# A change to a kernel

A Trainium2 kernel in Tile. Each change is traced through the code before it is run; then its result is given, and at the end why.

## The inputs

From the reference program:

~~~python
D_MODEL = 1024
BATCH = 1
SEQ = 256
DEPTH = 2
GRID_W = 64
CTX_LEN = 256
N_HEADS_A = 4
HEAD_DIM_A = 64
V_DIM_A = 2 * HEAD_DIM_A
ATTN_WIDTH = N_HEADS_A * V_DIM_A
SSM_WIDTH = D_MODEL // 2
SSM_GROUP = 16
SSM_GROUPS = SSM_WIDTH // SSM_GROUP
SSM_STATE = 64
D_FF = 4 * D_MODEL
Q_COLS = N_HEADS_A * 2 * HEAD_DIM_A
K_COLS = N_HEADS_A * 2 * HEAD_DIM_A
V_COLS = ATTN_WIDTH
U_COLS = SSM_WIDTH
G_COLS = 2 * D_MODEL
IN_SPLITS = (Q_COLS, Q_COLS + K_COLS, Q_COLS + K_COLS + V_COLS, Q_COLS + K_COLS + V_COLS + U_COLS)
IN_COLS = Q_COLS + K_COLS + V_COLS + U_COLS + G_COLS
Q_BLOCK = 128
ROPE_BASE = 10000.0
ROPE_AXIS_DIM = HEAD_DIM_A // 2
N_FREQ = ROPE_AXIS_DIM // 2
NORM_EPS = 1e-6
kernel_name = "hybrid_diffattn_s5_dit_trunk"
_drawn_inputs = setup_inputs
def setup_inputs(seed: int = 0) -> dict:
    key = jax.random.key(seed)
    ks = iter(jax.random.split(key, 40))
    def nrm(shape, std):
        return jax.random.normal(next(ks), shape, jnp.float32) * std
    D, G, P, Hg = D_MODEL, SSM_GROUPS, SSM_STATE, SSM_GROUP
    log_lo, log_hi = math.log(1e-3), math.log(1e-1)
    return {
        "x": nrm((BATCH, SEQ, D), 1.0),
        "c": nrm((BATCH, D), 1.0),
        "ctx": nrm((BATCH, CTX_LEN, D), 1.0),
        "c_ctx": nrm((D,), 1.0),
        "ada_w": nrm((DEPTH, D, 6 * D), 0.5 * D ** -0.5),
        "ada_b": nrm((DEPTH, 6 * D), 0.02),
        "norm_g": 1.0 + nrm((DEPTH, 4, D), 0.02),
        "w_in": nrm((DEPTH, D, IN_COLS), D ** -0.5),
        "gate_b": nrm((DEPTH, G_COLS), 0.02),
        "lam_qk": nrm((DEPTH, 4, HEAD_DIM_A), 0.1),
        "subln_g": 1.0 + nrm((DEPTH, V_DIM_A), 0.02),
        "w_br_a": nrm((DEPTH, ATTN_WIDTH, D), ATTN_WIDTH ** -0.5),
        "ssm_a_re": -0.5 * jnp.exp(nrm((DEPTH, 2, G, P), 0.05)),
        "ssm_a_im": jnp.pi * jnp.arange(P, dtype=jnp.float32) + nrm((DEPTH, 2, G, P), 0.01),
        "ssm_b_re": nrm((DEPTH, 2, G, P, Hg), (2 * Hg) ** -0.5),
        "ssm_b_im": nrm((DEPTH, 2, G, P, Hg), (2 * Hg) ** -0.5),
        "ssm_c_re": nrm((DEPTH, 2, G, Hg, P), (2 * P) ** -0.5),
        "ssm_c_im": nrm((DEPTH, 2, G, Hg, P), (2 * P) ** -0.5),
        "ssm_log_dt": log_lo + (log_hi - log_lo) * jax.random.uniform(next(ks), (DEPTH, 2, G), jnp.float32),
        "ssm_d": nrm((DEPTH, SSM_WIDTH), 0.5),
        "w_glu": nrm((DEPTH, SSM_WIDTH, SSM_WIDTH), SSM_WIDTH ** -0.5),
        "b_glu": nrm((DEPTH, SSM_WIDTH), 0.02),
        "w_br_s": nrm((DEPTH, SSM_WIDTH, D), SSM_WIDTH ** -0.5),
        "w_out": nrm((DEPTH, D, D), D ** -0.5),
        "w_mlp1": nrm((DEPTH, D, D_FF), D ** -0.5),
        "b_mlp1": nrm((DEPTH, D_FF), 0.02),
        "w_mlp2": nrm((DEPTH, D_FF, D), D_FF ** -0.5),
        "b_mlp2": nrm((DEPTH, D), 0.02),
    }
def setup_inputs(seed=0):
    import zlib
    import numpy as np
    out = dict(_drawn_inputs(seed))
    spreads = {}
    factors = {'norm_g': 3.332,
     'gate_b': 8.0,
     'lam_qk': 3.576,
     'subln_g': 6.556,
     'ssm_a_re': 200.0,
     'ssm_a_im': 23.504,
     'ssm_b_re': 131.056,
     'ssm_b_im': 123.104,
     'ssm_c_re': 131.616,
     'ssm_c_im': 126.752,
     'ssm_log_dt': 81.392,
     'w_glu': 3.566,
     'b_glu': 45.636,
     'b_mlp1': 6.52,
     'b_mlp2': 29.528}
    for name, (base, spread) in spreads.items():
        noise = np.random.default_rng([zlib.crc32(name.encode()), seed]).standard_normal(out[name].shape)
        drawn = base * np.exp(spread * noise) if base else spread * noise
        out[name] = jnp.asarray(drawn.astype(out[name].dtype))
    for name, factor in factors.items():
        out[name] = (out[name] * factor).astype(out[name].dtype)
    return out
~~~

## The kernel

This version passes the check below. Parts that the changes do not touch are left out, as marked.

~~~python
import math
from contextlib import ExitStack, nullcontext
import numpy as np
import concourse.bass as bass
import concourse.tile as tile
from concourse import mybir
F32 = mybir.dt.float32
F32R = mybir.dt.float32r
BF = mybir.dt.bfloat16
I32 = mybir.dt.int32
AF = mybir.ActivationFunctionType
OP = mybir.AluOpType
AX = mybir.AxisListType
D = 1024
DEPTH = 2
GRID_W = 64
NTOK = 256
NH = 4
NG = 32
HG = 16
NSTATE = 64
T = 8
NCH = NTOK // T
EPS = 1e-6
NUNIT = 114
U_U, U_K, U_V, U_Q, U_GA, U_GLU, U_GS, U_OUT, U_MLP = 0, 4, 8, 12, 16, 28, 30, 42, 50
V_GATE, V_B1, V_BGLU, V_D, V_SUB, NVEC = 0, 16, 48, 52, 56, 57
MAGIC = 12582912.0
HP = 0
TL = True
AJ = [13, 13]
SJ = [13, 13]
PM = [6, 0, 0, 0, 4]
AV = [(0, 0, 1, 2), (0, 0, 0, 1)]
KS = [3, 3]
LOT = 1
XNE = [1, 1]
VK = [(0, 0, 0, 0), (0, 0, 2, 2)]
VQ = [(2, 2, 2, 2), (2, 2, 2, 2)]
PK = [2, 2]
SN = [24, 32]
PAB = [3, 2]
LOP = [(0, U_U + i) for i in range(4)]
def trunk(tc, I, out):
    nc = tc.nc
    ctx = ExitStack()
    with ctx:
        P = lambda name, bufs, **k: ctx.enter_context(tc.tile_pool(name=name, bufs=bufs, **k))
        const = P("const", 1)
        act = P("act", 15)
        rawp = P("raw", 4)
        wp = P("w", 4)
        xp = P("xp", 3)
        mid = P("mid", 7)
        rowp = P("row", 1)
        small = P("small", 6)
        scn = P("scn", 2)
        perl = P("perl", 2)
        chk = P("chk", 1)
        dram = P("dram", 1, space=bass.MemoryType.DRAM)
        pa_ = P("pa", PAB[0], space=bass.MemoryType.PSUM)
        pd_ = P("pd", 1, space=bass.MemoryType.PSUM)
        pb_ = P("pb", PAB[1], space=bass.MemoryType.PSUM)
        pc_ = P("pc", 2, space=bass.MemoryType.PSUM)
        V, A, G, PE, S = nc.vector, nc.scalar, nc.gpsimd, nc.tensor, nc.sync
        def shaped(t, shape):
            n = 1
            for s in shape:
                n *= s
            v = t[:, :n]
            if len(shape) == 1:
                return v
            names = "abcde"[:len(shape)]
            return v.rearrange("p (" + " ".join(names) + ") -> p " + " ".join(names),
                               **{c: s for c, s in zip(names, shape)})
        def slot(shape, dt=F32, name="a"):
            return shaped(act.tile([128, 2048], dt, name=name, tag="a"), shape)
        def m2(n=512, dt=F32, name="m"):
            return mid.tile([128, 512], dt, name=name, tag="m")[:, :n]
        def xtile(name="x"):
            return xp.tile([128, 1024], F32, name=name, tag="x")
        def bank(name="mm"):
            return pa_.tile([128, 512], F32, name=name, tag="mm")
        def bbank(name="bb"):
            return pb_.tile([128, 512], F32, name=name, tag="bb")
        def tbank(name="tr"):
            return pc_.tile([128, 512], F32, name=name, tag="tr")
        def hp(n):
            return tc.high_priority(offset=n) if n else nullcontext()
        def f(ap):
            return ap.bitcast(F32)
        def split(hi, lo, src, eng=V):
            A.activation(hi, src, AF.Copy)
            eng.tensor_tensor(lo, src, f(hi), op=OP.subtract)
        def mm3(ps, sh, sl, mh, ml, first, last):
            PE.matmul(ps, sh, mh, start=first, stop=False)
            PE.matmul(ps, sh, ml, start=False, stop=False)
            PE.matmul(ps, sl, mh, start=False, stop=last)
        order = []
        for L in range(DEPTH):
            order += [(L, i) for i in range(U_U, U_V)] + [(L, i) for i in range(U_Q, U_GA)]
            order += [(L, i) for i in range(U_V, U_Q)]
# ... lines 103 to 115 left out
            order[mo:] = [(L, i) for i in seq]
        inact = {(L, U_OUT + i) for L in range(DEPTH) for i in (0, 1, 2, 3)}
        inact |= {(L, U_MLP + 8 * g + 4 + kp) for L in range(DEPTH) for g in (6, 7) for kp in range(2)}
        ready = {}
        pos = [0]
        def prefetch(n):
            while pos[0] < len(order) and len(ready) < n:
                L, i = order[pos[0]]
                pos[0] += 1
                with hp(HP):
                    raw = rawp.tile([128, 1024], F32, name="raw", tag="raw")
                    S.dma_start(out=raw, in_=I["wts"][L, i])
                    if (L, i) in inact:
                        both = slot([2, 1024], F32R, name="wact")
                        hi, lo = both[:, 0], both[:, 1]
                    else:
                        hi = wp.tile([128, 1024], F32R, name="whi", tag="whi")
                        lo = wp.tile([128, 1024], F32R, name="wlo", tag="wlo")
                    split(hi, lo, raw, G if (L, i) in LOP else V)
                ready[L, i] = (hi, lo)
        def unit(L, i, ahead=2):
            prefetch(1)
            assert (L, i) in ready, ((L, i), list(ready))
            u = ready.pop((L, i))
            prefetch(ahead)
            return u
        def uview(u, a):
            return [t.rearrange("p (a c) -> p a c", a=a) for t in u]
        cc = const.tile([128, 8, 2], F32, name="cc")
        S.dma_start(out=cc, in_=I["cc"])
        ident = const.tile([128, 128], F32, name="ident")
        rope = const.tile([128, 2, 256], F32, name="rope")
        vecs = [perl.tile([128, NVEC], F32, name="vec") for L in range(DEPTH)]
        junk = const.tile([128, 512], BF, name="junk")
        def sumsq(src, ss):
            A.activation(junk[:, :src.shape[-1]], src, AF.Square, accum_out=ss)
        def rsq(v, n):
            R = small.tile([128, 6, 4], F32, name="rsq")
# ... lines 154 to 167 left out
        def rms2(srcs):
            ss = small.tile([128, 4], F32, name="ss", tag="ss")
            sumsq(srcs[0], ss[:, 0:1])
            V.tensor_scalar(ss[:, 2:3], ss[:, 0:1], 1.0 / D, EPS, op0=OP.mult, op1=OP.add)
            sumsq(srcs[1], ss[:, 1:2])
            V.scalar_tensor_tensor(ss[:, 3:4], ss[:, 1:2], 1.0 / D, ss[:, 2:3], op0=OP.mult, op1=OP.add)
            return rsq(ss[:, 3:4], 1)
        cs = const.tile([128, 8, 32], F32, name="cs")
        V.memset(cs, 0.0)
        th = small.tile([128, 8, 2], F32, name="thc")
        A.activation(th, cc, AF.Tanh, scale=0.5)
        V.tensor_scalar(th, th, 0.5, 0.5, op0=OP.mult, op1=OP.add)
        V.tensor_tensor(cs[:, :, 0:2], cc, th, op=OP.mult)
        mods, ggd = {}, {}
        def rowld(L, g):
            ab = m2(name="ab")
            gr = m2(name="gr")
            S.dma_start(out=ab, in_=I["adab"][L, :, g])
            S.dma_start(out=gr, in_=I["grow"][L, :, g])
            return ab, gr
        def ada_gen(L, g):
            ps = pd_.tile([128, 512], F32, name="ada")
            ab = None
            if (L, g) == (0, 0):
                ab, gr = rowld(L, g)
            for k in range(8):
                if (L, g) == (0, 0) and k < 6:
                    full = slot([2, 1024], name="adaw")
                    S.dma_start(out=full.rearrange("p j c -> p (j c)"), in_=I["ada_w"][L, k * 128:(k + 1) * 128, 0:2048])
                for jp in range(2):
                    if (L, g) == (0, 0) and k < 6:
                        raw = full[:, jp]
                    else:
                        raw = rawp.tile([128, 1024], F32, name="raw", tag="raw")
                        S.dma_start(out=raw, in_=I["ada_w"][L, k * 128:(k + 1) * 128,
                                                           g * 2048 + jp * 1024:g * 2048 + (jp + 1) * 1024])
                    for jj in range(2):
                        j = 2 * jp + jj
                        PE.matmul(ps[32 * j:32 * j + 32, :], cs[:, k, :], raw[:, jj * 512:(jj + 1) * 512],
                                  start=(k == 0), stop=(k == 7))
                yield
            if ab is None:
                ab, gr = rowld(L, g)
            R = rowp.tile([128, 512], F32, name="row", tag="row")
            V.tensor_tensor(R, ps, ab, op=OP.add)
            lo, hi = slice(0, 64), slice(64, 128)
            if g == 0:
                V.scalar_tensor_tensor(R[hi], R[hi], 1.0, gr[hi], op0=OP.add, op1=OP.mult)
            elif g == 1:
                V.tensor_tensor(R[lo], R[lo], gr[lo], op=OP.mult)
            else:
                V.scalar_tensor_tensor(R[lo], R[lo], 1.0, gr[lo], op0=OP.add, op1=OP.mult)
                V.tensor_tensor(R[hi], R[hi], gr[hi], op=OP.mult)
            pt = ps
            for cb in range(4):
                PE.transpose(pt[:, cb * 128:(cb + 1) * 128], R[:, cb * 128:(cb + 1) * 128], ident)
            mt = perl.tile([128, 4, 4, 2], F32, name=f"mod{g}")
            V.tensor_copy(mt, pt.rearrange("p (cb j w) -> p j cb w", cb=4, j=4)[:, :, :, 0:2])
            mods[L, g] = mt.rearrange("p j cb v -> p (j cb) v")
            if g:
                dd = dram.tile([2, 1024], F32, name=f"ggd{L}_{g}")
                j0 = 0 if g == 1 else 2
                for j in range(2):
                    r = 32 * (j0 + j)
                    S.dma_start(out=dd[:, j * 512:(j + 1) * 512], in_=R[r:r + 2])
                ggd[L, g] = dd
            yield
        def gate_rep(L, which, vs):
            gg = slot([2, 1024], name="gg")
            d = ggd[L, 1 + which]
            nv = len(vs)
            S.dma_start(out=gg[:, 0:nv].rearrange("p v c -> p (v c)"),
                        in_=d[0:nv].rearrange("v c -> (v c)")[None, :].to_broadcast([128, nv * 1024]))
            return gg
        ssmt = {}
        def vt(n, eng, o, a, b, op):
            eng.tensor_tensor(o, a, b, op=op)
        def ssm_params(L):
# ... lines 246 to 251 left out
            def new():
                cnt[0] += 1
                return q[:, cnt[0] - 1]
            def ts(o, a, s1, s2, o0, o1):
                V.tensor_scalar(o, a, s1, s2, op0=o0, op1=o1)
            def stt(o, a, s, b, o0, o1):
                V.scalar_tensor_tensor(o, a, s, b, op0=o0, op1=o1)
            def tt(o, a, b, op):
                V.tensor_tensor(o, a, b, op=op)
            MU, AD, SU = OP.mult, OP.add, OP.subtract
# ... lines 262 to 264 left out
            def exp_(x, e, em1):
# ... lines 266 to 275 left out
                stt(e, t3, 1.0, s, AD, MU)
                if em1 is not None:
                    tt(t4, t3, s, MU)
                    ts(em1, s, -1.0, None, AD, OP.bypass)
# ... lines 280 to 286 left out
            exp_(a, ea, em1)
            yield
            c1 = 6.28125
            c2 = float(np.round((2 * math.pi - c1) * 2 ** 21) / 2 ** 21)
            c3 = 2 * math.pi - c1 - c2
            ts(t0, phi, 1.0 / (2 * math.pi), MAGIC, MU, AD)
# ... lines 293 to 308 left out
            stt(cm, sn, -2.0, sn, MU, MU)
            yield
            Lri = tb[:, 960:1536].rearrange("p (r k g) -> p r k g", r=2, k=9)
            Lr, Li = Lri[:, 0], Lri[:, 1]
# ... lines 313 to 332 left out
            for n in (1, 2, 4):
# ... lines 334 to 338 left out
                yr, yi = Lr[:, n + 1:2 * n + 1], Li[:, n + 1:2 * n + 1]
                tt(w, xr, br, MU)
                tt(w2, xi, bi, MU)
                tt(yr, w, w2, SU)
                tt(w, xr, bi, MU)
                tt(w2, xi, br, MU)
                tt(yi, w, w2, AD)
# ... lines 346 to 351 left out
            ar = perl.tile([128, 2, 2, 32], F32, name="ar")
# ... lines 353 to 359 left out
            ssmt[L]["et"] = [dram.tile([128, 8, 2, 128], F32, name=f"et{L}_{c}") for c in range(4)]
            ssmt[L]["cl"] = [dram.tile([128, 8, 2, 128], F32, name=f"cl{L}_{c}") for c in range(4)]
            ssmt[L]["kd"] = dram.tile([16, 32, 240], F32, name=f"kd{L}")
            yield
        def cmul(o, pr, pi, br, bi, n, engs, sign, shape):
            t = xtile("cm").rearrange("p (g s h) -> p g s h", g=shape[0], s=shape[1])
            e1, e2, e3 = engs
            e1.tensor_tensor(o, pr, br, op=OP.mult)
            e2.tensor_tensor(t, pi, bi, op=OP.mult)
            e3.tensor_tensor(o, o, t, op=sign)
        def ssm_chunk(L, c):
# ... lines 371 to 373 left out
            b2 = chk.tile([128, 2, 9, 16], F32, name="b2")
            b3 = chk.tile([128, 2, 8, 16], F32, name="b3")
            V.memset(b2[:, :, 8], 0.0)
            sh = [128, 8, 16]
            def bcast(a):
                return a[:, g8][:, :, None].to_broadcast(sh)
            t = m2(128, name="t").rearrange("p (g h) -> p g h", g=8)
            wr, wi, lr, li = (bcast(z[n]) for n in ("wr", "wi", "lr", "li"))
# ... lines 382 to 394 left out
            E = slot([2, 8, 128], name="E")
            pcg = z["pc"][:, :, :, g8]
            full = [128, 8, 8, 16]
            def pw(r, rev):
                a = pcg[:, r]
                if rev:
                    a = a[:, ::-1]
                return a.rearrange("p s g -> p g s")[:, :, :, None].to_broadcast(full)
            def hb(a):
                return a[:, :, None, :].to_broadcast(full)
            Ev = E.rearrange("p r g (s h) -> p r g s h", s=8)
            cmul(Ev[:, 0], pw(0, True), pw(1, True), hb(b3[:, 0]), hb(b3[:, 1]), 0, (V, V, V), OP.add, (8, 8))
            yield
            cmul(Ev[:, 1], pw(0, True), pw(1, True), hb(b3[:, 1]), hb(b3[:, 0]), 0, (G, G, V), OP.subtract, (8, 8))
            yield
            C = slot([8, 2, 128], name="CL")
            Cv = C.rearrange("p g r (s h) -> p g r s h", s=8)
            cmul(Cv[:, :, 0], pw(0, False), pw(1, False), hb(cch[:, 0]), hb(cch[:, 1]), 0, (V, V, V), OP.subtract, (8, 8))
            yield
            cmul(Cv[:, :, 1], pw(0, False), pw(1, False), hb(cch[:, 1]), hb(cch[:, 0]), 0, (G, G, V), OP.add, (8, 8))
            S.dma_start(out=z["cl"][c], in_=C)
            yield
            ET = slot([8, 2, 128], name="ET")
            for gp in range(4):
                pt = tbank("ett")
                for gi in range(2):
                    for r in range(2):
                        o = (gi * 2 + r) * 128
                        PE.transpose(pt[:, o:o + 128], E[:, r, 2 * gp + gi, :], ident)
                A.activation(ET[:, 2 * gp:2 * gp + 2].rearrange("p g r s -> p (g r s)"), pt, AF.Copy)
            S.dma_start(out=z["et"][c], in_=ET)
            yield
            pks = [tbank("kf"), tbank("kb")]
            b2f = b2.rearrange("p r g h -> p r (g h)")
            for d in range(2):
                ro = slice(64 * d, 64 * d + 64)
                for gi in range(8):
                    j, g2 = gi % 4, gi // 4
                    o = pks[d][32 * j:32 * j + 32, g2 * 128:(g2 + 1) * 128]
                    for r in range(2):
                        PE.matmul(o, b2f[ro, r, gi * 16:gi * 16 + 32], C[ro, gi, r, :],
                                  start=(r == 0), stop=(r == 1), tile_position=(64 * d, 32 * j))
            kt = m2(480, name="kt").rearrange("p (g n) -> p g n", g=2)
            pf, pb_ = (p[:, 0:256].rearrange("p (g n) -> p g n", g=2) for p in pks)
            V.tensor_copy(kt[:, :, 0:128], pb_)
            V.tensor_tensor(kt[:, :, 112:128], kt[:, :, 112:128], pf[:, :, 0:16], op=OP.add)
            V.tensor_copy(kt[:, :, 128:240], pf[:, :, 16:128])
            for j in range(4):
                S.dma_start(out=z["kd"][:, 8 * c + j:8 * c + j + 5:4], in_=kt[32 * j:32 * j + 16])
            z["done", c] = True
            yield
        def hstore(nt, name):
            per = 2048 // nt
            tl = [slot([per, nt], F32R, name=name) for _ in range(8 // per)]
            def get(k, n=1):
                t = tl[k // per]
                return t[:, k % per:k % per + n] if n > 1 else t[:, k % per]
            return get
        def norm_r(xt):
            return rms2([xt[:, 0:512], xt[:, 512:1024]])
        def norm_t(pt, xn, q):
            for j in range(4):
                PE.transpose(pt[:, j * 128:(j + 1) * 128], xn[:, (4 * q + j) * 128:(4 * q + j + 1) * 128], ident)
        def norm_e(pt, q, v, modA, modS, hh, hl, col, eng=V):
            hf = m2(name="hf")
            for j in range(4):
                k = 4 * q + j
                sl = slice(j * 128, (j + 1) * 128)
                if j % 2:
                    A.activation(hf[:, sl], pt[:, sl], AF.Identity, scale=modA[:, k, v:v + 1],
                                 bias=modS[:, k, v:v + 1])
                else:
                    V.tensor_scalar(hf[:, sl], pt[:, sl], modA[:, k, v:v + 1], modS[:, k, v:v + 1],
                                    op0=OP.mult, op1=OP.add)
            hf3 = hf.rearrange("p (j t) -> p j t", j=4)
            split(hh(4 * q, 4)[:, :, col:col + 128], hl(4 * q, 4)[:, :, col:col + 128], hf3, eng)
        def tail(n, load, mm, evac, gg, store, norm, ks):
            late = None
            for t in range(n):
# ... lines 474 to 476 left out
                ss = small.tile([128, 4], F32, name="ss", tag="ss")
                g2, v = gg(t)
                def first(half, ps):
                    src[half] = evac(t, half, ps)
                    sumsq(src[half], ss[:, half:half + 1])
                    if half == 0:
                        V.tensor_scalar(ss[:, 2:3], ss[:, 0:1], 1.0 / D, EPS, op0=OP.mult, op1=OP.add)
                    else:
                        V.scalar_tensor_tensor(ss[:, 3:4], ss[:, 1:2], 1.0 / D, ss[:, 2:3], op0=OP.mult, op1=OP.add)
                    rt[half] = m2(name="rt")
                    RTE[0 if evac is keep else 1][half].tensor_tensor(
                        rt[half], src[half], g2[:, v, half * 512:(half + 1) * 512], op=OP.mult)
                ps0 = (bank, bbank)[0]("mo")
# ... lines 490 to 492 left out
                mm(t, 1, ps1, range(ks))
                if late is not None:
                    late()
                mm(t, 1, ps1, range(ks, 8))
# ... lines 497 to 501 left out
                S.dma_start(out=store(t), in_=x)
                if norm is None:
                    continue
                modA, modS, hh, hl, col = norm(t)
                r = norm_r(x)
                xn = slot([1024], name="xn")
                for q in range(2):
                    if XNE[q]:
                        A.activation(xn[:, q * 512:q * 512 + 512], x[:, q * 512:q * 512 + 512], AF.Copy, scale=r)
                    else:
                        V.tensor_scalar(xn[:, q * 512:q * 512 + 512], x[:, q * 512:q * 512 + 512], r, None, op0=OP.mult)
                def late(xn=xn, v=v, t=t, modA=modA, modS=modS, hh=hh, hl=hl, col=col):
                    for q in range(2):
                        pt = tbank("ht")
                        for j in range(4):
                            PE.transpose(pt[:, j * 128:(j + 1) * 128], xn[:, (4 * q + j) * 128:(4 * q + j + 1) * 128],
                                         ident)
                        norm_e(pt, q, v, modA, modS, hh, hl, col, G if t < n - LOT else V)
            if late is not None:
                late()
        def keep(t, half, ps):
            return ps
        RTE = [[V, V], [G, G]]
        bgq = []
        def pump(n=1):
            for _ in range(n):
                while bgq:
                    try:
                        next(bgq[0])
                        break
                    except StopIteration:
                        bgq.pop(0)
                else:
                    return
        def run(g):
            for _ in g:
                pass
        def step(g, n):
            for _ in range(n):
                if next(g, "end") == "end":
                    return
        xs = [I["x"][t * 128:(t + 1) * 128] for t in range(4)]
        par = ssm_params(0)
        step(par, 1)
        ag = ada_gen(0, 0)
        step(ag, 2)
        S.dma_start(out=ident, in_=I["ident"])
        for c in range(4):
            bgq.append(ssm_chunk(0, c))
        xt, xr = [], []
        for t in range(4):
            if t % 2 == 0:
                xx = slot([2, 1024], name="x0")
            x = xx[:, t % 2]
            S.dma_start(out=x, in_=xs[t])
            xt.append(x)
            step(ag, 1)
        run(par)
        for t in range(4):
            r = norm_r(xt[t])
            A.activation(xt[t], xt[t], AF.Copy, scale=r)
        step(ag, 2)
        pump(PM[0])
        pre = []
        for t in range(2):
            for q in range(2):
                pt = (bank, bbank)[(2 * t + q) % 2]("ht")
                norm_t(pt, xt[t], q)
                pre.append(pt)
        run(ag)
        hh, hl = hstore(512, "hh"), hstore(512, "hl")
        prefetch(1)
        for t in range(4):
            for q in range(2):
                if t < 2:
                    pt = pre[2 * t + q]
                else:
                    pt = tbank("ht")
                    norm_t(pt, xt[t], q)
                norm_e(pt, q, 1 if t < 2 else 0, mods[0, 0][:, 8:16], mods[0, 0][:, 0:8], hh, hl, t * 128)
            prefetch(1 + t)
            pump(PM[1 + t])
        for L in range(DEPTH):
            S.dma_start(out=vecs[L], in_=I["vec"][L])
        S.dma_start(out=rope, in_=I["rope"])
        for L in range(DEPTH):
            last = L == DEPTH - 1
            li = 0.8 - 0.6 * math.exp(-0.3 * L)
            vec = vecs[L]
            z = ssmt[L]
            tiles = [2, 3] if last else [0, 1, 2, 3]
            ntl = len(tiles)
            nt = 256 if last else 512
            t0 = tiles[0]
            lc0 = 256 if last else 0
            if last:
                hh, hl = hh1, hl1
            hv = perl.tile([128, 21], F32, name="hv")
            V.tensor_scalar(hv[:, 0:16], vec[:, V_GATE:V_GATE + 16], 0.5, None, op0=OP.mult)
            V.tensor_scalar(hv[:, 16:20], vec[:, V_BGLU:V_BGLU + 4], 0.5, None, op0=OP.mult)
            V.tensor_scalar(hv[:, 20:21], vec[:, V_SUB:V_SUB + 1], 1.0 - li, None, op0=OP.mult)
            lq = m2(256, name="lamqk")
            S.dma_start(out=lq, in_=I["lamqk"][L:L + 1].to_broadcast([128, 256]))
            lq = lq.rearrange("p (a d) -> p a d", a=4)
            ls = small.tile([128, 4], F32, name="ls", tag="ss")
            lj = m2(128, name="lj").rearrange("p (a d) -> p a d", a=2)
            V.tensor_tensor(lj, lq[:, 0:4:2], lq[:, 1:4:2], op=OP.mult)
            V.tensor_reduce(ls[:, 0:2], lj, axis=AX.X, op=OP.add)
            A.activation(ls[:, 0:2], ls[:, 0:2], AF.Exp)
            V.tensor_tensor(ls[:, 2:3], ls[:, 1:2], ls[:, 0:1], op=OP.subtract)
            nlam = perl.tile([128, 1], F32, name="nlam")
            V.tensor_scalar(nlam, ls[:, 2:3], -li, None, op0=OP.add)
            def proj(u, mh, ml, c0, n, kn=8, b=0, name="pj", ps=None, bk=bank, o0=0):
                if ps is None:
                    ps = bk(name)
                wh, wl = uview(u, 8)
                for k in range(kn):
                    mm3(ps[:, o0:o0 + n], wh[:, b * kn + k], wl[:, b * kn + k], mh(k)[:, c0:c0 + n],
                        ml(k)[:, c0:c0 + n], k == 0, k == kn - 1)
                return ps
            def halves(units, mh, ml, name):
                us = [unit(L, i, 4 - len(units)) for i in units]
                pss = [(bbank if i >= PAB[0] else bank)(name) for i in range(len(units))]
                for c0 in (0, 256):
                    for u, ps in zip(us, pss):
                        proj(u, mh, ml, c0, 256, ps=ps, o0=c0)
                return pss
            if L == 0:
                bgq.append(ada_gen(0, 1))
                bgq.append(ada_gen(0, 2))
            uT = slot([4, 512], name="uT")
            ud = dram.tile([512, 512], F32, name=f"ud{L}")
            pss = halves([U_U + b for b in range(4)], hh, hl, "u")
            for b in range(4):
                A.activation(uT[:, b].rearrange("p (s e c) -> p e s c", s=8, e=2),
                             pss[b].rearrange("p (e s c) -> p e s c", e=2, s=8), AF.Copy)
                A.dma_start(out=ud[b * 128:(b + 1) * 128], in_=uT[:, b])
            U = slot([32, 64], name="U")
# ... lines 640 to 642 left out
            def rope_(dst, ps, n, scale):
                A.activation(dst, ps[:, :n], AF.Copy, scale=scale)
                lt = dst[:, n - 256:n]
                sh = m2(256, name="sh")
                V.stream_shuffle(sh, lt, [(i + 16) % 32 for i in range(32)])
                G.tensor_tensor(sh, sh, rope[:, 1], op=OP.mult)
                V.tensor_tensor(lt, lt, rope[:, 0], op=OP.mult)
                V.tensor_tensor(lt, lt, sh, op=OP.add)
            Vt = [slot([32, 2, 32], name="Vt") for _ in range(2)]
            Ur = U.rearrange("p g (e c) -> p g e c", e=2)[:, :, :, ::-1]
            def vgen():
                for c in range(4):
                    while ("done", c) not in z:
                        pump()
                    ET = slot([8, 2, 128], name="ETl")
                    S.dma_start(out=ET, in_=z["et"][c])
                    for g4 in range(2):
# ... lines 660 to 668 left out
                        for e in range(2):
                            A.activation(Vt[e][:, :, :, gs].rearrange("p i r g -> p g r i"),
                                         pv[:, :, :, 32 * e:32 * e + 32], AF.Copy)
                        yield
            vg = vgen()
            kT = slot([4, 512], name="kT")
            for b in range(4):
                ps = proj(unit(L, U_K + b), hh, hl, 0, 512, name="k")
                rope_(kT[:, b], ps, 512, 1.0)
                step(vg, VK[L][b])
                pump(PK[L])
            qT = slot([4, nt], name="qT")
            for b in range(4):
                ps = proj(unit(L, U_Q + b), hh, hl, lc0, nt, name="q")
                rope_(qT[:, b], ps, nt, 0.125)
                step(vg, VQ[L][b])
                pump()
            def scan():
                for i in range(1, 63):
                    cur, prev = Vt[i // 32][:, i % 32], Vt[(i - 1) // 32][:, (i - 1) % 32]
                    s1 = scn.tile([128, 2, 2, 32], F32, name="s1")
                    e = V if i <= SN[L] else G
                    e.tensor_tensor(s1, prev[:, None].to_broadcast([128, 2, 2, 32]), z["ar"], op=OP.mult)
                    e.tensor_tensor(cur, cur, s1[:, :, 0], op=OP.add)
                    e.tensor_tensor(cur, cur, s1[:, :, 1], op=OP.add)
                    yield
            def segtiles():
                if not last:
                    yield 0, 256
                    yield 1, 256
                yield 2, 512
                yield 3, 512
            oh, ol = slot([4, nt], F32R, name="oh"), slot([4, nt], F32R, name="ol")
            def att1(t, nk, h):
                qc = (t - t0) * 128
                mx = small.tile([128, 2], F32, name="mx", tag="mx")
                lsum = small.tile([128, 2], F32, name="lsum", tag="lsum")
# ... lines 706 to 719 left out
            def att2(t, nk, h, p, po):
                pt = tbank("pdt")
                nkt = nk // 128
                for j in range(nkt):
                    PE.transpose(pt[:, j * 128:(j + 1) * 128], p[:, j * 128:(j + 1) * 128], ident)
                pd = m2(nk, name="pdT")
                A.activation(pd, pt[:, :nk], AF.Copy)
                for j in range(nkt):
                    PE.matmul(po[:, h * 128:(h + 1) * 128], pd[:, j * 128:(j + 1) * 128],
                              Vk[:, j, h * 128:(h + 1) * 128], start=(j == 0), stop=(j == nkt - 1))
            def att3(t, po):
                qc = (t - t0) * 128
                ss = small.tile([128, 4], F32, name="sso", tag="ss")
# ... lines 733 to 781 left out
            def m1(k):
                return m1s[k // per][:, k % per]
            def ta(k):
                if k // per == len(tas):
                    tas.append(slot([per, nt], name="ta"))
                return tas[k // per][:, k % per]
            A_ = 2 if not last else 4
            ncol = 128 // A_
            S2 = []
            def s2copy():
# ... lines 792 to 794 left out
                for gh in range(2):
# ... lines 796 to 798 left out
                    F_, B_ = slice(0, 64), slice(64, 128)
# ... lines 800 to 823 left out
            def ygen():
                Ms = {}
                for gh in range(2):
                    M = slot([16, 128], name="M")
# ... lines 828 to 832 left out
                for b in range(8 // A_):
                    ps = bbank("y")
                    for a in range(A_):
                        for gi in range(4):
                            g = b * 4 * A_ + 4 * a + gi
                            if g % 4 == 0:
                                CL = xtile("CLl").rearrange("p (g r n) -> p g r n", g=4, r=2)
# ... lines 840 to 850 left out
            N = nt
# ... lines 852 to 877 left out
            def pa_unit(fp):
                u = unit(L, U_GA + 3 * fp)
                for b in range(2):
                    k = 2 * fp + b
                    pa = proj(u, lambda j: oh[:, j], lambda j: ol[:, j], 0, nt, kn=4, b=b, name="pa")
                    V.scalar_tensor_tensor(m1(k), m1(k), 1.0, pa[:, :nt], op0=OP.add, op1=OP.mult)
# ... lines 884 to 913 left out
            def yview(t, j):
                if last:
                    return t[:, j]
                return t[:, j].rearrange("p (s e c) -> p e s c", s=8, e=2)
# ... lines 918 to 937 left out
            xd = dram.tile([512, 1024], F32, name=f"xm{L}")
            def mo_mm(ti, half, ps, ks):
                c = slice(ti * 128, ti * 128 + 128)
                for k in ks:
                    wh, wl = ws[half, k // 2]
                    mm3(ps, mh(k)[:, c], ml(k)[:, c], wh[:, k % 2], wl[:, k % 2], k == 0, k == 7)
# ... lines 944 to 949 left out
            if not last:
                for g in range(3):
                    bgq.append(ada_gen(L + 1, g))
                bgq.append(ssm_params(L + 1))
                def later(c):
                    yield from ssm_chunk(L + 1, c)
                for c in range(4):
                    bgq.append(later(c))
            accs = [slot([2, 1024], name="acc") for _ in range(ntl // 2)]
            def acc(ti, half):
                return accs[ti // 2][:, ti % 2, half * 512:(half + 1) * 512]
            bias2 = xtile("bias2")
            S.dma_start(out=bias2, in_=I["b2"][L:L + 1].to_broadcast([128, 1024]))
            hid = {}
            def act2(fb, ps):
                if fb % 2 == 0:
                    hid[fb // 2] = slot([2, 2, nt], F32R, name="hid")
                zz = m2(nt, name="zz")
                V.tensor_scalar(zz, ps[:, :nt], vec[:, V_B1 + fb:V_B1 + fb + 1], 0.0, op0=OP.add, op1=OP.max)
                hi, lo = hid[fb // 2][:, fb % 2, 0], hid[fb // 2][:, fb % 2, 1]
                A.activation(hi, zz, AF.Square)
                G.tensor_tensor(zz, zz, zz, op=OP.mult)
                V.tensor_tensor(lo, zz, f(hi), op=OP.subtract)
                pump()
            def mlp1(fb):
                act2(fb, proj(unit(L, U_MLP + 8 * (fb // 4) + fb % 4), h2, l2, 0, nt, name="m1p", bk=bbank))
            NGRP = 8
# ... lines 977 to 982 left out
            for grp in range(NGRP - 1):
# ... lines 984 to 986 left out
                def hk(k, hl_, c):
                    return hid[(4 * grp + k) // 2][:, k % 2, hl_, c]
                if not end:
                    for half in range(2):
                        ws = [uview(unit(L, U_MLP + 8 * grp + 4 + 2 * half + kp), 2) for kp in range(2)]
                        for ti in range(ntl):
# ... lines 993 to 1000 left out
                            if ti % 2:
                                pump()
                    for fb in range(2, 4):
                        mlp1(4 * grp + 4 + fb)
                else:
                    for g in bgq:
                        run(g)
                    bgq.clear()
                    gg = gate_rep(L, 1, [0] if last else [0, 1])
                    ws = [[uview(unit(L, U_MLP + 8 * g + 4 + 2 * half + kp, 0 if (half, g, kp) == (1, 7, 1) else 1), 2)
                           for g in (6, 7) for kp in range(2)] for half in range(2)]
                    if not last:
                        hh1, hl1 = hstore(512, "hh"), hstore(512, "hl")
                        xd = dram.tile([512, 1024], F32, name=f"xe{L}")
                    def m2_mm(ti, half, ps, ks):
                        c = slice(ti * 128, ti * 128 + 128)
                        for k in ks:
                            wh, wl = ws[half][k // 2]
                            mm3(ps, hk(k, 0, c), hk(k, 1, c), wh[:, k % 2], wl[:, k % 2], k == 0, k == 7)
                    def add(ti, half, ps):
                        V.tensor_tensor(acc(ti, half), ps, acc(ti, half), op=OP.add)
                        return acc(ti, half)
# ... lines 1023 to 1026 left out
                    tail(ntl, lambda ti: old[ti], m2_mm, add, lambda ti: (gg, vv(ti)),
                         (lambda ti: out[ti * 128:(ti + 1) * 128]) if last else (lambda ti: xs[tiles[ti]]),
                         None if last else
                         (lambda ti: (mods[L + 1, 0][:, 8:16], mods[L + 1, 0][:, 0:8], hh1, hl1, tiles[ti] * 128)), KS[1])
def _blocks_a(w, cols):
    k = w.shape[0] // 128
    return w[:, cols].reshape(k, 128, -1, 128).transpose(2, 1, 0, 3)
def _blocks_b(w, n):
    k = w.shape[0] // 128
    return w.reshape(k // 2, 2, 128, n, 512).transpose(3, 0, 2, 1, 4)
def layout(x, c, ctx, c_ctx, ada_w, ada_b, norm_g, w_in, gate_b, lam_qk, subln_g, w_br_a,
           ssm_a_re, ssm_a_im, ssm_b_re, ssm_b_im, ssm_c_re, ssm_c_im, ssm_log_dt, ssm_d,
           w_glu, b_glu, w_br_s, w_out, w_mlp1, b_mlp1, w_mlp2, b_mlp2):
    r = {}
    perm = lambda a: a.reshape(NCH, T, D).transpose(1, 0, 2).reshape(NTOK, D)
    r["x"] = np.concatenate([perm(ctx[0]), perm(x[0])], 0)
    r["cc"] = np.stack([c[0], c_ctx], -1).reshape(8, 128, 2).transpose(1, 0, 2)
    r["ada_w"] = ada_w
    ab = ada_b.reshape(DEPTH, 3, 4, 512).transpose(0, 2, 1, 3)
    r["adab"] = np.repeat(ab, 32, axis=1)
    g = norm_g.reshape(DEPTH, 4, 2, 512)
    gr = np.stack([np.concatenate([g[:, 0], g[:, 0]], 1), np.concatenate([g[:, 1], g[:, 1]], 1),
                   np.concatenate([g[:, 2], g[:, 3]], 1)], 2)
    r["grow"] = np.repeat(gr, 32, axis=1)
    un = []
    for L in range(DEPTH):
        A = lambda w, lo, hi: _blocks_a(w, slice(lo, hi)).reshape(-1, 128, 1024)
        def A4(w):
            b = _blocks_a(w, slice(0, w.shape[1]))
            return b.reshape(-1, 2, 128, 512).transpose(0, 2, 1, 3).reshape(-1, 128, 1024)
        wi = w_in[L]
        parts = [A(wi, 1536, 2048), A(wi, 512, 1024), _blocks_b(wi[:, 1024:1536], 1).reshape(-1, 128, 1024),
                 A(wi, 0, 512)]
        ga, gs = A(wi, 2048, 3072), A(wi, 3072, 4096)
        bra, brs = A4(w_br_a[L]), A4(w_br_s[L])
        for fp in range(4):
            parts += [bra[fp:fp + 1], ga[2 * fp:2 * fp + 2]]
        parts.append(A4(w_glu[L]))
        for fp in range(4):
            parts += [brs[fp:fp + 1], gs[2 * fp:2 * fp + 2]]
        parts.append(_blocks_b(w_out[L], 2).reshape(-1, 128, 1024))
        m1 = A(w_mlp1[L], 0, 4096)
        m2 = _blocks_b(w_mlp2[L], 2).reshape(2, 8, 2, 128, 1024)
        for gp in range(8):
            parts += [m1[4 * gp:4 * gp + 4], m2[:, gp].reshape(4, 128, 1024)]
        un.append(np.concatenate(parts, 0))
    r["wts"] = np.stack(un)
    assert r["wts"].shape[1] == NUNIT
    fm = lambda a: a.reshape(DEPTH, -1, 128).transpose(0, 2, 1)
    r["vec"] = np.concatenate([fm(gate_b), fm(b_mlp1), fm(b_glu), fm(ssm_d), fm(subln_g)], 2)
    r["b2"] = b_mlp2
    r["lamqk"] = lam_qk.reshape(DEPTH, 256)
    dp = lambda a: a.transpose(0, 1, 3, 2).reshape(DEPTH, 128, NG)
    ld = np.repeat(ssm_log_dt[:, :, None, :], NSTATE, axis=2).reshape(DEPTH, 128, NG)
    r["sa"] = np.stack([dp(ssm_a_re), dp(ssm_a_im), ld], 2)
    bb = lambda a: a.transpose(0, 1, 3, 2, 4).reshape(DEPTH, 128, NG, HG)
    cb = lambda a: a.transpose(0, 1, 4, 2, 3).reshape(DEPTH, 128, NG, HG)
    r["sbc"] = np.stack([bb(ssm_b_re), bb(ssm_b_im), cb(ssm_c_re), cb(ssm_c_im)], 2)
    nf = 16
    inv = (np.float32(10000.0) ** (-np.arange(nf, dtype=np.float32) / np.float32(nf))).astype(np.float32)
    tok = np.arange(NTOK).reshape(NCH, T).T.reshape(-1)
    ang = np.stack([(tok // GRID_W).astype(np.float32)[:, None] * inv,
                    (tok % GRID_W).astype(np.float32)[:, None] * inv], 0)
    cos, sin = np.cos(ang).transpose(0, 2, 1), np.sin(ang).transpose(0, 2, 1)
    co = np.concatenate([cos, cos], 1).reshape(64, NTOK)
    si = np.concatenate([-sin, sin], 1).reshape(64, NTOK)
    r["rope"] = np.stack([np.concatenate([co, co]), np.concatenate([si, si])], 1)
    r["ident"] = np.eye(128, dtype=np.float32)
    return {k: np.ascontiguousarray(v, dtype=np.float32) for k, v in r.items()}
def build(arrays):
    import concourse.bacc as bacc
    nc = bacc.Bacc("TRN2", target_bir_lowering=False, num_devices=1)
    I = {k: nc.dram_tensor("in_" + k, v.shape, mybir.dt.from_np(v.dtype), kind="ExternalInput").ap()
         for k, v in arrays.items()}
    out = nc.dram_tensor("out_0", (NTOK, D), F32, kind="ExternalOutput").ap()
    with tile.TileContext(nc, schedule_with_timeline_sim=TL) as tc:
        trunk(tc, I, out)
    return nc
def kernel(**inputs):
    from concourse.bass_utils import run_bass_kernel_spmd
    arrays = layout(**{k: np.asarray(v) for k, v in inputs.items()})
    nc = build(arrays)
    r = run_bass_kernel_spmd(nc, [{"in_" + k: v for k, v in arrays.items()}], core_ids=[0])
    o = r.results[0]["out_0"]
    return np.ascontiguousarray(o.reshape(T, NCH, D).transpose(1, 0, 2).reshape(1, NTOK, D))
~~~

## The check

Each version is built for the chip and then run in the instruction-level simulator with its race detector on. The run must end, and the outputs must be finite and agree with the reference within bounds. A version can fail by a data race, a semaphore race, a deadlock, NaN or inf, wrong values, a read of memory that it has not written, or a refusal by the build. The simulator fills memory that was never written with NaN and refuses most reads of bytes that still belong to an earlier tile. Tile gives a tile its slot at its first write; tiles of one tag take their slots in the order in which the code first writes them, while other ready work may be reordered; a deadlock over slots is found when the kernel is built.

## Change 1, to the kernel above

~~~diff
--- before.py
+++ after.py
@@ -24,13 +24,14 @@
 EPS = 1e-6
 NUNIT = 114
 U_U, U_K, U_V, U_Q, U_GA, U_GLU, U_GS, U_OUT, U_MLP = 0, 4, 8, 12, 16, 28, 30, 42, 50
-V_GATE, V_B1, V_BGLU, V_D, V_SUB, NVEC = 0, 16, 48, 52, 56, 57
+V_GATE, V_B1, V_BGLU, V_D, V_SUB, V_AB, V_G0, NVEC = 0, 16, 48, 52, 56, 57, 73, 81
 MAGIC = 12582912.0
 HP = 0
 TL = True
 AJ = [13, 13]
 SJ = [13, 13]
-PM = [6, 0, 0, 0, 4]
+PM = [6,1,0,4]
+AK = 5
 AV = [(0, 0, 1, 2), (0, 0, 0, 1)]
 KS = [3, 3]
 LOT = 1
@@ -53,7 +54,7 @@
         xp = P("xp", 3)
         mid = P("mid", 7)
         rowp = P("row", 1)
-        small = P("small", 6)
+        small = P("small", 5)
         scn = P("scn", 2)
         perl = P("perl", 2)
         chk = P("chk", 1)
@@ -182,20 +183,17 @@
         def rowld(L, g):
             ab = m2(name="ab")
             gr = m2(name="gr")
-            S.dma_start(out=ab, in_=I["adab"][L, :, g])
-            S.dma_start(out=gr, in_=I["grow"][L, :, g])
+            S.dma_start(out=ab, in_=I["adab"][L, :, g - 1])
+            S.dma_start(out=gr, in_=I["grow"][L, :, g - 1])
             return ab, gr
         def ada_gen(L, g):
             ps = pd_.tile([128, 512], F32, name="ada")
-            ab = None
-            if (L, g) == (0, 0):
-                ab, gr = rowld(L, g)
             for k in range(8):
-                if (L, g) == (0, 0) and k < 6:
+                if (L, g) == (0, 0) and k < AK:
                     full = slot([2, 1024], name="adaw")
                     S.dma_start(out=full.rearrange("p j c -> p (j c)"), in_=I["ada_w"][L, k * 128:(k + 1) * 128, 0:2048])
                 for jp in range(2):
-                    if (L, g) == (0, 0) and k < 6:
+                    if (L, g) == (0, 0) and k < AK:
                         raw = full[:, jp]
                     else:
                         raw = rawp.tile([128, 1024], F32, name="raw", tag="raw")
@@ -206,13 +204,16 @@
                         PE.matmul(ps[32 * j:32 * j + 32, :], cs[:, k, :], raw[:, jj * 512:(jj + 1) * 512],
                                   start=(k == 0), stop=(k == 7))
                 yield
-            if ab is None:
-                ab, gr = rowld(L, g)
             R = rowp.tile([128, 512], F32, name="row", tag="row")
-            V.tensor_tensor(R, ps, ab, op=OP.add)
             lo, hi = slice(0, 64), slice(64, 128)
             if g == 0:
-                V.scalar_tensor_tensor(R[hi], R[hi], 1.0, gr[hi], op0=OP.add, op1=OP.mult)
+                A.activation(R[:, 0:256], ps[:, 0:256], AF.Copy)
+                V.tensor_copy(R[:, 256:512], ps[:, 256:512])
+            else:
+                ab, gr = rowld(L, g)
+                V.tensor_tensor(R, ps, ab, op=OP.add)
+            if g == 0:
+                pass
             elif g == 1:
                 V.tensor_tensor(R[lo], R[lo], gr[lo], op=OP.mult)
             else:
@@ -222,7 +223,15 @@
             for cb in range(4):
                 PE.transpose(pt[:, cb * 128:(cb + 1) * 128], R[:, cb * 128:(cb + 1) * 128], ident)
             mt = perl.tile([128, 4, 4, 2], F32, name=f"mod{g}")
-            V.tensor_copy(mt, pt.rearrange("p (cb j w) -> p j cb w", cb=4, j=4)[:, :, :, 0:2])
+            ptv = pt.rearrange("p (cb j w) -> p j cb w", cb=4, j=4)[:, :, :, 0:2]
+            if g:
+                V.tensor_copy(mt, ptv)
+            else:
+                def col(o, n):
+                    return vecs[L][:, o:o + 4 * n].rearrange("p (j c) -> p j c", j=n)[:, :, :, None].to_broadcast(
+                        [128, n, 4, 2])
+                V.tensor_tensor(mt, ptv, col(V_AB, 4), op=OP.add)
+                V.scalar_tensor_tensor(mt[:, 2:4], mt[:, 2:4], 1.0, col(V_G0, 2), op0=OP.add, op1=OP.mult)
             mods[L, g] = mt.rearrange("p j cb v -> p (j cb) v")
             if g:
                 dd = dram.tile([2, 1024], F32, name=f"ggd{L}_{g}")
@@ -434,6 +443,8 @@
                     for r in range(2):
                         PE.matmul(o, b2f[ro, r, gi * 16:gi * 16 + 32], C[ro, gi, r, :],
                                   start=(r == 0), stop=(r == 1), tile_position=(64 * d, 32 * j))
+            if (L, c) == (0, 0):
+                yield
             kt = m2(480, name="kt").rearrange("p (g n) -> p g n", g=2)
             pf, pb_ = (p[:, 0:256].rearrange("p (g n) -> p g n", g=2) for p in pks)
             V.tensor_copy(kt[:, :, 0:128], pb_)
@@ -543,24 +554,32 @@
         xs = [I["x"][t * 128:(t + 1) * 128] for t in range(4)]
         par = ssm_params(0)
         step(par, 1)
+        for L in range(DEPTH):
+            S.dma_start(out=vecs[L], in_=I["vec"][L])
         ag = ada_gen(0, 0)
         step(ag, 2)
         S.dma_start(out=ident, in_=I["ident"])
         for c in range(4):
             bgq.append(ssm_chunk(0, c))
-        xt, xr = [], []
-        for t in range(4):
+        xt = []
+        def xload():
+            t = len(xt)
             if t % 2 == 0:
-                xx = slot([2, 1024], name="x0")
-            x = xx[:, t % 2]
+                xx.append(slot([2, 1024], name="x0"))
+            x = xx[-1][:, t % 2]
             S.dma_start(out=x, in_=xs[t])
             xt.append(x)
-            step(ag, 1)
-        run(par)
-        for t in range(4):
+        def xnorm(t):
             r = norm_r(xt[t])
             A.activation(xt[t], xt[t], AF.Copy, scale=r)
-        step(ag, 2)
+        xx = []
+        for t in range(2):
+            xload()
+            step(ag, 1)
+        step(ag, 4)
+        run(par)
+        for t in range(2):
+            xnorm(t)
         pump(PM[0])
         pre = []
         for t in range(2):
@@ -571,18 +590,21 @@
         run(ag)
         hh, hl = hstore(512, "hh"), hstore(512, "hl")
         prefetch(1)
-        for t in range(4):
+        xload()
+        xload()
+        prefetch(4)
+        for q in range(2):
+            for t in range(2):
+                norm_e(pre[2 * t + q], q, 1, mods[0, 0][:, 8:16], mods[0, 0][:, 0:8], hh, hl, t * 128)
+        pump(PM[1])
+        for t in (2, 3):
+            xnorm(t)
+        for t in (2, 3):
             for q in range(2):
-                if t < 2:
-                    pt = pre[2 * t + q]
-                else:
-                    pt = tbank("ht")
-                    norm_t(pt, xt[t], q)
-                norm_e(pt, q, 1 if t < 2 else 0, mods[0, 0][:, 8:16], mods[0, 0][:, 0:8], hh, hl, t * 128)
-            prefetch(1 + t)
-            pump(PM[1 + t])
-        for L in range(DEPTH):
-            S.dma_start(out=vecs[L], in_=I["vec"][L])
+                pt = tbank("ht")
+                norm_t(pt, xt[t], q)
+                norm_e(pt, q, 0, mods[0, 0][:, 8:16], mods[0, 0][:, 0:8], hh, hl, t * 128)
+            pump(PM[t])
         S.dma_start(out=rope, in_=I["rope"])
         for L in range(DEPTH):
             last = L == DEPTH - 1
@@ -1043,9 +1065,9 @@
     r["cc"] = np.stack([c[0], c_ctx], -1).reshape(8, 128, 2).transpose(1, 0, 2)
     r["ada_w"] = ada_w
     ab = ada_b.reshape(DEPTH, 3, 4, 512).transpose(0, 2, 1, 3)
-    r["adab"] = np.repeat(ab, 32, axis=1)
+    r["adab"] = np.repeat(ab, 32, axis=1)[:, :, 1:]
     g = norm_g.reshape(DEPTH, 4, 2, 512)
-    gr = np.stack([np.concatenate([g[:, 0], g[:, 0]], 1), np.concatenate([g[:, 1], g[:, 1]], 1),
+    gr = np.stack([np.concatenate([g[:, 1], g[:, 1]], 1),
                    np.concatenate([g[:, 2], g[:, 3]], 1)], 2)
     r["grow"] = np.repeat(gr, 32, axis=1)
     un = []
@@ -1073,7 +1095,8 @@
     r["wts"] = np.stack(un)
     assert r["wts"].shape[1] == NUNIT
     fm = lambda a: a.reshape(DEPTH, -1, 128).transpose(0, 2, 1)
-    r["vec"] = np.concatenate([fm(gate_b), fm(b_mlp1), fm(b_glu), fm(ssm_d), fm(subln_g)], 2)
+    r["vec"] = np.concatenate([fm(gate_b), fm(b_mlp1), fm(b_glu), fm(ssm_d), fm(subln_g),
+                               fm(ada_b[:, 0:2048]), fm(norm_g[:, 0])], 2)
     r["b2"] = b_mlp2
     r["lamqk"] = lam_qk.reshape(DEPTH, 256)
     dp = lambda a: a.transpose(0, 1, 3, 2).reshape(DEPTH, 128, NG)
~~~

### Trace

1. The hunks in order.
 - Constants: V_AB=57, V_G0=73, NVEC 57→81; PM becomes [6,1,0,4]; AK=5.
 - `small`: bufs 6→5.
 - `rowld`: DRAM index g→g-1. `ada_gen`: the early rowld for (0,0) goes, and 5 k-blocks use `adaw` slots of tag "a" instead of 6.
 - `ada_gen` evacuation: g==0 fills `R` with an A copy and a V copy. Bias and gain are now applied after the transpose, from `vecs[L]`.
 - `ssm_chunk`: a yield for (0,0) between the `pks` matmuls and `kt` (tag "tr", 2 banks).
 - Prologue: vecs loads move up, x loads split in pairs through `xload`/`xnorm`, norm_e reordered, prefetch(4) in one call.
 - `layout`: adab and grow lose the g=0 entry; vec gains 24 columns.

2. Are the columns in range? Old vec columns are 16+32+4+4+1 = 57. `fm(ada_b[:, 0:2048])` gives 16 columns (57..72) and `fm(norm_g[:, 0])` gives 8 (73..80), in total 81 = NVEC. `vecs` tiles are [128, NVEC], so the DMA shapes agree. Closed.

3. Does g-1 hit the right row? adab was [L,128,3,512] and is cut with `[:, :, 1:]`, so g=1→0 and g=2→1. grow now stacks g[:,1] twice, then (g[:,2], g[:,3]), the former entries 1 and 2. rowld is called only under `else` of `if g == 0`, so index -1 never occurs. Closed.

4. Is the new arithmetic the old one? The old code: R = ps+ab, then rows 64..127 become (R+1)*gr. Partition 32j+w, column cb*128+p of `ps` holds feature 512j+128cb+p. After transposing, `mt[p, j, cb, v]` holds it. `col(V_AB, 4)` splits 16 columns as (j c) with c=4, so column 4j+cb, partition p is ada_b[512j+128cb+p]: equal. `col(V_G0, 2)` for mt j=2,3 takes column 4(j-2)+cb, which is norm_g[512(j-2)+128cb+p]. The old gr was g halves 0,1,0,1, so j=2 used half 0 and j=3 half 1: equal. Result (ps+ab+1)*g, as before.

5. Are the operands legal? `V.tensor_tensor(mt, ptv, col(V_AB, 4))` has one PSUM input and one SBUF input with a zero last step; `ptv` has three free dims (j, cb, w), the form that the old copy read. The scalar_tensor_tensor has only SBUF inputs starting at partition 0. `R` is filled whole: `cs` is memset over 32 columns, so every row of `ps` was written by the matmuls. These close.

6. Could the A copy of `ps[:, 0:256]` and the V copy of `ps[:, 256:512]` collide in one bank? The Trainium skill's PSUM page says two engines on one bank and quadrant collide even on disjoint columns, reads with reads included. Both accesses are of the one tile `ps`, and Tile orders two engines' accesses to one bank within a tensor, so a wait stands between them. The later transposes into `pt = ps` read R, and WAR on `ps` is tracked also, hence they follow both copies. Closed by Tile's bank tracking.

7. Who writes `vecs` before `col` reads it? `S.dma_start(out=vecs[L], ...)` for both L is now traced before `ada_gen(0, 0)` starts, and the read is in run(ag). ada_gen(1,0) reads vecs[1], which is also loaded. The two tiles fit the two bufs of `perl`. The old late loads are removed, and later users still see the same tiles. The loop leaves trunk's L at 1, but `ada_gen` and `col` use the parameter L, and the main loop rebinds it.

8. Are the ada_gen steps still complete? step(ag,2) runs k=0,1; two single steps run k=2,3; step(ag,4) runs k=4..7, in total 8. run(ag) then does the evacuation, mods[0,0] exists before norm_e. k=5,6,7 take 6 `raw` tiles from 4 bufs; each is released by its matmuls, already traced. Fine.

9. Can tag "a" (15 slots) block? Printed first writes in order: adaw0, adaw1, x0a, adaw2, adaw3, adaw4, E, C, ET, x0b, then hh and hl tiles (4): 5+1+3+1+4 = 14, against 6+2+3+4 = 15 formerly. Slots inside the left-out part of ssm_params and ssm_chunk are not visible. adaw slots are also freed by matmuls with no dependence on later slots. No cycle in the printed lines.

10. Does the new yield hold both "tr" banks while another tile wants one? Printed yields of the chunk: after Ev0 (1), Ev1 (2), Cv0 (3), Cv1 (4), ET (5), new (6), end (7). pump(6) stops with `pks` kf and kb occupied. Next come `pre` tiles, on `bank`,`bbank`,`bank`,`bbank` (pa 3, pb 2), not tbank; run(ag) uses pd_; norm_e on `pre` allocates no bank. Then pump(PM[1]=1) traces the three V reads of `pks`, before the first `tbank("ht")` for t=2. Each ht bank thus waits on reads already traced. This holds if lines 371-373 and 382-394 hold no yield. They are unseen, though the former PM[0]=6 matches the six printed yields of one whole chunk.

11. What does the rest of the pump do? pump(PM[2]=0), then pump(PM[3]=4): the first next on chunk 0 raises StopIteration, it is popped, and chunk 1 runs four yields to Cv1. The former 6+4 ended there too. `("done", 0)` is set before yield 7, so vgen finds it.

12. Is `xt` used safely? xload(2) creates a slot at t%2==0 and xload(3) uses the second half. `xx = []` is bound before the first call. xnorm(2), (3) follow their loads and precede norm_t. `xr` dropped from trunk has no printed reader; ssm_params' xr is set in unseen lines.

13. norm_e with q outer: pre[2t+q] matches the append order (t outer, q inner), v=1 for t<2, 0 for t=2,3, columns t*128. All four column blocks of both halves are written before the projections.

14. prefetch(1) then prefetch(4) fills 4 whi, 4 wlo and 4 raw, equal to the bufs; the former loop also ended at four ready. No fifth is asked for. Closed.

15. Space: vec grows 24×4 = 96 bytes a tile, two tiles, 192; `small` gives back one buffer per tag, the printed rsq alone 96 bytes plus thc 64 plus ss, mx, lsum. Does five deep suffice? In xnorm and tail each ss and r is consumed by instructions traced right after. The lifetimes of mx and lsum in att1 are partly left out and cannot be judged.

16. Forecast: no fault in the printed lines. The riskiest new access is the V read of `pks` after the yield; the single pump(1) before the first `tbank("ht")` closes it. Remaining doubt lies in hidden yields and in `small` depth for attention.

Verdict before the run: it passes the check (chance of passing: 86 in 100).

### Result

The version passed the check.

## Why change 1 passed

A near version deadlocked:

~~~text
DeadlockException: Deadlock detected!
Tile b2_1018 (needed by I-1020, InstMemset from kernel.py::385) is waiting for a slot of tag 'b2' (without tag= or offset=, a tile's tag is its name) of pool 'chk' (bufs=1); all of that tag's slots are held by b2_596.
Tile ht_540 (needed by I-541, InstMatmult from kernel.py::468) is waiting for a slot of tag 'tr' of pool 'pc' (bufs=2); all of that tag's slots are held by kb_388, kf_387.
Tile whi_861 (needed by I-863, InstActivation from kernel.py::94) is waiting for a slot of tag 'whi' (without tag= or offset=, a tile's tag is its name) of pool 'w' (bufs=4); all of that tag's slots are held by whi_457, whi_466, whi_472, whi_478.
[cut]
~~~

From that version to this one:

~~~diff
--- before.py
+++ after.py
@@ -31,5 +31,5 @@
 AJ = [13, 13]
 SJ = [13, 13]
-PM = [6, 0, 0, 0, 4]
+PM = [6,1,0,4]
 AK = 5
 AV = [(0, 0, 1, 2), (0, 0, 0, 1)]
@@ -597,4 +597,5 @@
             for t in range(2):
                 norm_e(pre[2 * t + q], q, 1, mods[0, 0][:, 8:16], mods[0, 0][:, 0:8], hh, hl, t * 128)
+        pump(PM[1])
         for t in (2, 3):
             xnorm(t)
@@ -604,5 +605,5 @@
                 norm_t(pt, xt[t], q)
                 norm_e(pt, q, 0, mods[0, 0][:, 8:16], mods[0, 0][:, 0:8], hh, hl, t * 128)
-            pump(PM[1 + t])
+            pump(PM[t])
         S.dma_start(out=rope, in_=I["rope"])
         for L in range(DEPTH):
~~~

The risky place is the new `yield` in `ssm_chunk` for `(0, 0)`, between the `pks` matmuls and `kt`. `pump(PM[0])` with 6 stops there, so `kf` and `kb` hold both slots of tag "tr" (`pc_`, 2 bufs). Here `pump(PM[1])` with 1 then traces the three V reads of `pks` before the first `tbank("ht")`, so that tile waits only on earlier-traced work.

The near version had `PM = [6, 0, 0, 0, 4]` and no such pump. The reads came only from `pump(PM[1 + t])` at t=3, after all four `ht` tiles of t=2 and 3. Its message says `ht_540` waits for tag 'tr', held by `kb_388, kf_387`.

The cycle likely closes through tag "m": by the rule stated with the check, tiles of one tag are first written in code order, so `kt` comes after the `hf` tiles of t=2 and 3, and those are written from `ht`. `kt` must be written to release `kf` and `kb`. The visible part of the message does not show `kt`. The waits for `b2_1018` and `whi_861` are likely consequences.

In the kernel before the change no yield stood there, so `pump(PM[0])` traced a whole chunk, the `kt` reads included. The near build gave no program, so nothing reaches a chip.

The trace in hindsight. The forecast was right. Step 10 decided it: it counted the yields, found `kf` and `kb` held after `pump(PM[0])`, and closed the matter with `pump(PM[1])` before `tbank("ht")`. Recounted: the new yield is the sixth, the `pre` tiles use `bank` and `bbank`, and tag "tr" has 2 slots. The doubt in step 10 about yields in unseen lines is settled by the near version's message, which shows `kb_388, kf_387` holding both slots when `ht_540` asks. The pass in the build settles the tag "a" and `small` slot doubts of steps 9 and 15 for this version; both steps rested partly on left-out lines.

To carry over. When a generator gains a yield between writing PSUM tiles and reading them, list the tiles it holds there and, if they hold all the slots of their tag, check that the pump which traces the reads comes, in code order, before the next request for a tile of that tag, and that the readers' own output tag does not queue behind the waiting work.
